# A change to a kernel

A Trainium2 kernel in raw Bass for eight cores. Each change is traced through the code before it is run; then its result is given, and at the end why.

## The inputs

From the reference program:

~~~python
D_MODEL = 1024
BATCH = 16
SEQ = 4096
DEPTH = 1
PLE_DIM = 256
CHUNK = 128
RET_HEADS = 4
RET_V_DIM = D_MODEL // RET_HEADS
RET_QK_DIM = RET_V_DIM // 2
RET_WIDTH = RET_HEADS * RET_V_DIM
SGU_GROUPS = 4
SGU_WIDTH = D_MODEL
SGU_GROUP_DIM = SGU_WIDTH // SGU_GROUPS
ROPE_BASE = 10000.0
NORM_EPS = 1e-6
GN_EPS = 1e-5
IN_SPLITS = (RET_HEADS * RET_QK_DIM, RET_HEADS * RET_QK_DIM, RET_WIDTH, RET_WIDTH,
             SGU_WIDTH, SGU_WIDTH, SGU_WIDTH, D_MODEL, D_MODEL)
IN_WIDTH = sum(IN_SPLITS)
kernel_name = 'hybrid_retention_sgu_block'
def setup_inputs(seed: int = 0) -> dict:
    key = jax.random.key(seed)
    ks = jax.random.split(key, 13)
    f32 = jnp.float32
    nrm = lambda k, shape, scale: jax.random.normal(k, shape, f32) * scale
    return {
        'x': jax.random.normal(ks[0], (BATCH, SEQ, D_MODEL), f32),
        'p': jax.random.normal(ks[1], (DEPTH, BATCH, SEQ, PLE_DIM), f32),
        'w_in': nrm(ks[2], (DEPTH, D_MODEL, IN_WIDTH), D_MODEL ** -0.5),
        'w_ret_out': nrm(ks[3], (DEPTH, RET_WIDTH, D_MODEL), RET_WIDTH ** -0.5),
        'w_sgu_out': nrm(ks[4], (DEPTH, SGU_WIDTH, D_MODEL), SGU_WIDTH ** -0.5),
        'w_out': nrm(ks[5], (DEPTH, D_MODEL, D_MODEL), D_MODEL ** -0.5),
        'sgu_ws': nrm(ks[6], (DEPTH, SGU_GROUPS, CHUNK, CHUNK), CHUNK ** -0.5),
        'sgu_bs': 1.0 + nrm(ks[7], (DEPTH, SGU_GROUPS, CHUNK), 0.01),
        'w_ple_gate': nrm(ks[8], (DEPTH, D_MODEL, D_MODEL), D_MODEL ** -0.5),
        'w_ple_proj': nrm(ks[9], (DEPTH, PLE_DIM, D_MODEL), PLE_DIM ** -0.5),
        'g_mixer': 1.0 + nrm(ks[10], (DEPTH, D_MODEL), 0.05),
        'g_ple': 1.0 + nrm(ks[11], (DEPTH, D_MODEL), 0.05),
        'g_final': 1.0 + nrm(ks[12], (D_MODEL,), 0.05),
    }
~~~

## The kernel

This version passes the check below. Parts that the changes do not touch are left out, as marked.

~~~python
import numpy as np
from contextlib import ExitStack
import concourse.bass as bass
import concourse.mybir as mybir
from concourse.bass_utils import run_bass_kernel_spmd
F32 = mybir.dt.float32
BF16 = mybir.dt.bfloat16
AF = mybir.ActivationFunctionType
ALU = mybir.AluOpType
N_CORES = 8
D = 1024
SEQ = 4096
TOK = 2 * SEQ
ST = 512
NST = TOK // ST
NCH = ST // 128
PLE = 256
NBLK = 24
NRING = 4
NORM_EPS = 1e-6
GN_EPS = 1e-5
OFF_Q, OFF_K, OFF_V, OFF_RG, OFF_SU, OFF_SV, OFF_SG, OFF_MR, OFF_MS = 0, 512, 1024, 2048, 3072, 4096, 5120, 6144, 7168
B_Q, B_K, B_SV, B_SU, B_SG, B_V, B_RG = 0, 1, 2, 4, 6, 8, 10
B_MR0, B_MS0, B_MR1, B_MS1, B_RO1, B_SO1, B_RO0, B_SO0 = 12, 13, 14, 15, 16, 17, 18, 19
B_WO, B_PG = 20, 22
C_DT, C_XI, C_ZF, C_GF, C_GMIX, C_GPLE, C_END = 0, 512, 1024, 1536, 2560, 2568, 2576
W_MASK, W_WST, W_END = 0, 128, 640
MG_PLAN = [(0, 0), (1, 0), (0, 4), (1, 4)]
OR_ORDER = (6, 7, 0, 1, 2, 3)
def v3(ap, a, b):
    return ap.rearrange("p (a b) -> p a b", a=a, b=b)
def psum_groups(nst):
# ... lines 33 to 35 left out
    def take(name):
        nonlocal n
        out.append((name, (0, 5, 6, 7)[n % 4] if ret else n % 8))
        n += 1
# ... lines 40 to 88 left out
        for kind, c in (("d", 0), ("d", 1), ("t", 0), ("d", 2), ("t", 1), ("d", 3), ("t", 2), ("e", 0),
                        ("t", 3), ("e", 1), ("e", 2), ("e", 3)):
# ... lines 91 to 101 left out
def psum_table(nst):
    used = [0] * 8
    table = {}
    for name, k in psum_groups(nst):
        table[name] = (k, used[k])
        used[k] += 1
    return table
def block_last_group(s, b):
    if b < B_SV:
        return ("qk", s, 3, b - B_Q)
    if b < B_SU:
        return ("sv", s, 3, b - B_SV)
    if b < B_SG:
        return ("su", s, 4 * (b - B_SU) + 3)
    if b < B_V:
        return ("sg", s, 4 * (b - B_SG) + 3)
    if b < B_RG:
        return ("v", s, 3, b - B_V)
    if b < B_MR0:
        return ("rg", s, 3, b - B_RG)
    if b < B_RO1:
        return ("mg", s, (b - B_MR0) % 2, 4 * ((b - B_MR0) // 2) + 3)
    if b < B_WO:
        return (("or", "os")[(b - B_RO1) % 2], s, 7 - 4 * ((b - B_RO1) // 2))
    if b < B_PG:
        return ("d", s, 3, b - B_WO)
    return ("eg", s, 3, b - B_PG)
def build_program(decay, nst=NST):
    nc = bass.Bass("TRN2", target_bir_lowering=False)
    x_d = nc.dram_tensor("x", [TOK, D], F32, kind="ExternalInput").ap()
    p_d = nc.dram_tensor("p", [TOK, PLE], F32, kind="ExternalInput").ap()
    wall_d = nc.dram_tensor("wall", [NBLK, 128, 8, 512], F32, kind="ExternalInput").ap()
    wpp_d = nc.dram_tensor("wpp", [128, 2, 1024], F32, kind="ExternalInput").ap()
    cpack_d = nc.dram_tensor("cpack", [128, C_END], F32, kind="ExternalInput").ap()
    wspack_d = nc.dram_tensor("wspack", [128, W_END], F32, kind="ExternalInput").ap()
    cstab_d = nc.dram_tensor("cstab", [8, 128, 3 * 4 * 64], F32, kind="ExternalInput").ap()
    ident_d = nc.dram_tensor("ident", [128, 128], F32, kind="ExternalInput").ap()
    bs2_d = nc.dram_tensor("bs2", [2, 512], F32, kind="ExternalInput").ap()
    out_d = nc.dram_tensor("out", [TOK, D], F32, kind="ExternalOutput").ap()
    wsc_d = nc.dram_tensor("wsc", [NBLK, 128, 8, 512], BF16, kind="Internal").ap()
    with ExitStack() as es:
        E = es.enter_context
        def sb(name, shape, dt):
            return E(nc.sbuf_tensor(name, shape, dt))
        def sem(name):
            return E(nc.semaphore(name))
        def sems(name, n):
            return [sem(f"{name}{i}") for i in range(n)]
        cpk = sb("cpk", [128, C_END], F32)
        ident = sb("identb", [128, 128], BF16)
        wsT = sb("wsT", [128, 512], BF16)
        ones2 = sb("ones2", [2, 128], BF16)
        browr = sb("browr", [2, 4, 512], BF16)
        mh = sb("mh", [128, 8], F32)
        wpp = sb("wppb", [128, 2, 1024], BF16)
        ring = sb("ring", [128, NRING, 8 * 512], BF16)
        Fp = sb("Fp", [128, 4, 1024], F32)
        F2 = sb("F2", [128, 4, 512], F32)
        Xr = sb("Xr", [128, 4, 1024], F32)
        Hp = sb("Hp", [128, 5, 1024], BF16)
        Bp = sb("Bp", [128, 2, 512], BF16)
        sigl = sb("sigl", [128, 8, 512], BF16)
        junk = sb("junk", [128, 1024], BF16)
        hT = sb("hT", [128, 2, 8 * 512], BF16)
        vbuf = sb("vbuf", [128, 4, 1024], BF16)
        gu = sb("gu", [128, 8, 512], BF16)
        qkT = sb("qkT", [128, 8, 512], BF16)
        qxT = sb("qxT", [128, 4, 512], BF16)
# ... lines 170 to 177 left out
        PT = sb("pT", [128, 3, 256], BF16)
        CS = sb("cs", [128, 2, 768], F32)
# ... lines 180 to 187 left out
        bank = [E(nc.psum_tensor(f"bank{i}", [128, 512], F32)) for i in range(8)]
        U = psum_table(nst)
        bank_full = sems("bank_full", 8)
        bank_evac = sems("bank_evac", 8)
        x_in = sems("x_in", 4)
        xr_in = sems("xr_in", 4)
        xr_out = sems("xr_out", 4)
        p_in = sems("p_in", 3)
        cs_in = sems("cs_in", 2)
        ring_in = sems("ring_in", NRING)
        ring_cast = sems("ring_cast", NRING)
        wsc_out = sems("wsc_out", NBLK)
        bs_in, id_in, ws_in, cpk_in, wpp_in = sem("bs_in"), sem("id_in"), sem("ws_in"), sem("cpk_in"), sem("wpp_in")
        const_pool = sem("const_pool")
        const_dve = sem("const_dve")
        a_h, sq_done = sem("a_h"), sem("sq_done")
        ms_done = sem("ms_done")
        a_rstd, d_rstd, e_rstd, sv_rstd, ret_rstd = (sem("a_rstd"), sem("d_rstd"), sem("e_rstd"), sem("sv_rstd"),
                                                     sem("ret_rstd"))
        kz_done, xadd_done, state_zero = sem("kz_done"), sem("xadd_done"), sem("state_zero")
        rope_done, sv_stats, sv_aggr, sv_eps, svn_done = (sem("rope_done"), sem("sv_stats"), sem("sv_aggr"),
                                                          sem("sv_eps"), sem("svn_done"))
        gated, state_done, rt_stats, rt_aggr, ret_eps, rgs_done = (sem("gated"), sem("state_done"), sem("rt_stats"),
                                                                   sem("rt_aggr"), sem("ret_eps"), sem("rgs_done"))
        merged_done, xo_done = sem("merged_done"), sem("xo_done")
        def full(*name):
            k, n = U[name]
            return bank_full[k], n + 1
        def evac(*name):
            k, n = U[name]
            return bank_evac[k], n + 1
        def bankof(*name):
            return bank[U[name][0]]
        def slot_in(s, b):
            k = b % NRING
            if s == 0:
                return ring_cast[k], 16 * (b // NRING + 1)
            return ring_in[k], 16 * ((s - 1) * (NBLK // NRING) + b // NRING + 1)
        def blk(b):
            return v3(ring[:, b % NRING], 8, 512)
        def hTv(s):
            return v3(hT[:, s % 2], 8, 512)
        def sq(kind, s, c):
            first = 4 + 12 * s + (4 if s + 1 < nst else 0)
            return sq_done, {"a": c if s == 0 else 4 + 12 * (s - 1) + c, "d": first + c, "e": first + 4 + c}[kind] + 1
        def cs4(s):
            return CS[:, s % 2].rearrange("p (t c f) -> p t c f", t=3, c=4, f=64)
        def chunk(c):
            return slice(c * 128, (c + 1) * 128)
        def half(hf):
            return slice(hf * 512, (hf + 1) * 512)
        DTm = cpk[:, C_DT:C_XI]
        XIm = v3(cpk[:, C_XI:C_ZF], 4, 128)
        ZFm = cpk[:, C_ZF:C_GF]
        GFm = cpk[:, C_GF:C_GMIX]
        GMIX = cpk[:, C_GMIX:C_GPLE]
        GPLE = cpk[:, C_GPLE:C_END]
        bs2, hi2f, lo2f, hi2 = F2[0:2, 0, :], F2[0:2, 1, :], F2[0:2, 2, :], Bp[0:2, 0, :]
        wsp = Fp[:, 0, :]
        def hp_h(s, c):
            return Hp[:, (20 * s + c) % 5]
        def hp_rot(s, c):
            return Hp[:, (20 * s + 4 + c) % 5]
        def hp_rgs(s, c):
            return Hp[:, (20 * s + 8 + 2 * c) % 5]
        def hp_rn(s, c):
            return Hp[:, (20 * s + 9 + 2 * c) % 5]
        def hp_x1(s, c):
            return Hp[:, (20 * s + 20 + c) % 5]
        block = E(nc.Block())
        @block.tensor
        def _(h):
            def claim(*name):
                k, n = U[name]
                if n > 0:
                    h.wait_ge(bank_evac[k], n)
                return bank[k][:]
            def done(ins, *name):
                ins.then_inc(bank_full[U[name][0]], 1)
            def proj(name, s, c, b):
                hv = hTv(s)
                w = blk(b)
                if c == 0:
                    h.wait_ge(*slot_in(s, b))
                o = claim(*name)
                for kt in range(8):
                    ins = h.matmul(o, lhsT=hv[:, kt, chunk(c)], rhs=w[:, kt, :], start=(kt == 0), stop=(kt == 7))
                done(ins, *name)
            def projT(name, src, b, m):
                w = blk(b)
                o = claim(*name)
                for kt in range(8):
                    ins = h.matmul(o, lhsT=w[:, kt, chunk(m)], rhs=src[:, kt, :], start=(kt == 0), stop=(kt == 7))
                done(ins, *name)
            def transposes(name, src, n):
                pb = claim(*name).bitcast(BF16)
                for k in range(n):
                    ins = h.transpose(out=pb[:, chunk(k)], in_=src[:, chunk(k)], identity=ident[:])
                done(ins, *name)
            def a_tr(s, c):
                h.wait_ge(a_h, 4 * s + c + 1)
                transposes(("at", s, c), hp_h(s, c), 8)
            def ret_s(s, c):
                o = claim("rs", s, c)
                for hd in range(4):
                    ins = h.matmul(o[:, chunk(hd)], lhsT=qkT[:, 4 + hd, chunk(c)], rhs=qkT[:, hd, chunk(c)], start=True, stop=True)
                done(ins, "rs", s, c)
            def ret_a(s, c):
                o = [claim("rr", s, c, 0), claim("rr", s, c, 1)]
                h.wait_ge(*evac("rs", s, c))
                if s % 8 == 0 and c == 0:
                    h.wait_ge(state_zero, 2 * (s // 8) + 2)
# ... lines 300 to 318 left out
            def ret_t(s, c):
                h.wait_ge(*evac("rr", s, c, 1))
                transposes(("rt", s, c), hp_rn(s, c), 8)
            def outp_s(s, dt):
                b = B_SO1 if dt >= 4 else B_SO0
                if dt % 4 == 0:
                    h.wait_ge(*slot_in(s, b))
                projT(("os", s, dt), gu, b, dt % 4)
            def outp_r(s, dt):
                b = B_RO1 if dt >= 4 else B_RO0
                if dt % 4 == 0:
                    h.wait_ge(*slot_in(s, b))
                if dt == 4:
                    for c in range(NCH):
                        h.wait_ge(*evac("rt", s, c))
                projT(("or", s, dt), retT, b, dt % 4)
            def d_st(s, c):
                for hf in range(2):
                    w = blk(B_WO + hf)
                    if c == 0:
                        h.wait_ge(*slot_in(s, B_WO + hf))
                        h.wait_ge(merged_done, 8 * s + 8)
                    o = claim("d", s, c, hf)
                    for kt in range(8):
                        ins = h.matmul(o, lhsT=mergedT[:, kt, chunk(c)], rhs=w[:, kt, :], start=(kt == 0), stop=(kt == 7))
                    done(ins, "d", s, c, hf)
            def d_tr(s, c):
                h.wait_ge(*evac("d", s, c, 0))
                h.wait_ge(*evac("d", s, c, 1))
                transposes(("dt", s, c), hp_x1(s, c), 8)
                i = 4 * s + c
                h.wait_ge(p_in[i % 3], 16 * (i // 3 + 1))
                transposes(("pt", s, c), Pb[:, i % 3], 2)
            def e_st(s, c):
                i = 4 * s + c
                h1 = v3(H1T[:, i % 3], 8, 128)
                pt = v3(PT[:, i % 3], 2, 128)
                h.wait_ge(*evac("dt", s, c))
                h.wait_ge(*evac("pt", s, c))
                for hf in range(2):
                    w = blk(B_PG + hf)
# ... lines 360 to 374 left out
            for s in range(nst):
                nxt = s + 1 < nst
                hv = hTv(s)
                for c in range(NCH):
                    h.wait_ge(*evac("at", s, c))
                    for j in range(2):
                        proj(("qk", s, c, j), s, c, B_Q + j)
# ... lines 382 to 384 left out
                for dt in range(8):
                    if dt % 4 == 0:
                        h.wait_ge(*slot_in(s, B_SU + dt // 4))
                    projT(("su", s, dt), hv, B_SU + dt // 4, dt % 4)
                for dt in range(8):
                    if dt % 4 == 0:
                        h.wait_ge(*slot_in(s, B_SG + dt // 4))
                    projT(("sg", s, dt), hv, B_SG + dt // 4, dt % 4)
                for c in range(NCH):
                    h.wait_ge(rope_done, 4 * s + c + 1)
                    transposes(("qt", s, c), hp_rot(s, c), 8)
                if s == 0:
                    h.wait_ge(const_pool, 2)
                    h.wait_ge(const_dve, 6)
                h.wait_ge(svn_done, 4 * s + 4)
                for dt in range(8):
                    g = dt // 2
                    o = claim("mix", s, dt)
                    h.matmul(o, lhsT=ones2[0:2, :], rhs=browr[0:2, g, :], start=True, stop=False)
                    for c in range(NCH):
                        ins = h.matmul(o[:, chunk(c)], lhsT=vbuf[:, c, chunk(dt)], rhs=wsT[:, chunk(g)], start=False,
                                       stop=(c == NCH - 1))
                    done(ins, "mix", s, dt)
                for c in range(NCH):
                    for hf in range(2):
                        proj(("v", s, c, hf), s, c, B_V + hf)
                for c in range(NCH):
                    for hf in range(2):
                        proj(("rg", s, c, hf), s, c, B_RG + hf)
                for c in range(NCH):
                    h.wait_ge(*evac("qt", s, c))
                    for hf in range(2):
                        h.wait_ge(*evac("v", s, c, hf))
                ret_s(s, 0)
                for c in range(NCH):
# ... lines 420 to 429 left out
                for dt in range(8):
                    h.wait_ge(*evac("mix", s, dt))
                outp_s(s, 4)
                outp_s(s, 5)
# ... lines 434 to 458 left out
        def _(h):
            squares = [0]
            def square(src, st):
                if squares[0] > 0:
                    h.wait_ge(sq_done, squares[0])
                h.activation(out=junk[:], in_=src, func=AF.Square, accum_out=st[:, 0:1]).then_inc(sq_done, 1)
                squares[0] += 1
            def a_sq(s, c):
                h.wait_ge(x_in[c], 16 * (s + 1))
                square(Fp[:, c], st_a[:, c])
            def a_cp(s, c):
                h.wait_ge(a_rstd, 4 * s + c + 1)
                if s > 0:
                    h.wait_ge(*full("rt", s - 1, 3))
                h.activation(out=hp_h(s, c), in_=Fp[:, c], func=AF.Copy, scale=st_a[:, c, 1:2]).then_inc(a_h, 1)
            def est(s, c):
                h.wait_ge(d_rstd, 4 * s + c + 1)
                for hf in range(2):
                    h.wait_ge(*full("eg", s, c, hf))
                    i = 2 * (4 * s + c) + hf
                    if i >= 4:
                        h.wait_ge(xadd_done, i - 3)
                    k, _ = U[("eg", s, c, hf)]
                    h.activation(out=F2[:, i % 4], in_=bank[k][:], func=AF.Sigmoid, scale=st_d[:, c, 1:2]).then_inc(bank_evac[k], 1)
            def est_tail(s, c):
                i = 4 * s + c
                h.wait_ge(xadd_done, 2 * i + 2)
                square(Xr[:, c], st_e[:, c])
            def evict(name, out, func):
                k, _ = U[name]
                h.wait_ge(*full(*name))
                h.activation(out=out, in_=bank[k][:], func=func).then_inc(bank_evac[k], 1)
            def ret_t(s, c):
                k, _ = U[("rt", s, c)]
                h.wait_ge(*full("rt", s, c))
                h.activation(out=retT[:, :, chunk(c)], in_=v3(bank[k][:].bitcast(BF16), 8, 128), func=AF.Copy).then_inc(bank_evac[k], 1)
            for c in range(NCH):
                a_sq(0, c)
            for c in range(NCH):
                a_cp(0, c)
            for s in range(nst):
# ... lines 500 to 508 left out
                for dt in range(8):
                    if dt >= 2:
                        h.wait_ge(gated, 8 * s + dt - 1)
                    elif s > 0:
                        h.wait_ge(*full("rr", s - 1, 3, 1))
                    evict(("sg", s, dt), Bp[:, dt % 2], AF.Silu)
                h.wait_ge(*full("mix", s, 7))
                for c in range(NCH):
                    for hf in range(2):
# ... lines 518 to 539 left out
                def d_sq(c):
                    h.wait_ge(*evac("d", s, c, 0))
                    h.wait_ge(*evac("d", s, c, 1))
                    square(Xr[:, c], st_d[:, c])
                for c in range(NCH):
# ... lines 545 to 554 left out
        def _(h):
            def a_tr(s, c):
                k, _ = U[("at", s, c)]
                h.wait_ge(*full("at", s, c))
                if s >= 2 and c == 0:
                    h.wait_ge(*full("mg", s - 2, 1, 7))
                h.tensor_tensor(out=hTv(s)[:, :, chunk(c)], in0=v3(bank[k][:].bitcast(BF16), 8, 128),
                                in1=GMIX.unsqueeze(2).to_broadcast([128, 8, 128]), op=ALU.mult).then_inc(bank_evac[k], 1)
            def qk(s, c):
                t4 = cs4(s)
# ... lines 565 to 574 left out
                for j in range(2):
                    k, _ = U[("qk", s, c, j)]
                    xv = bank[k][:].rearrange("p (h t f) -> p h t f", h=4, t=2, f=64)
                    hs = slice(4 * j, 4 * j + 4)
                    h.wait_ge(*full("qk", s, c, j))
                    h.tensor_tensor(out=tav[:, hs], in0=xv, in1=cosb, op=ALU.mult)
                    h.tensor_tensor(out=tbv[:, hs, 0, :], in0=xv[:, :, 1, :], in1=nsin, op=ALU.mult)
                    h.tensor_tensor(out=tbv[:, hs, 1, :], in0=xv[:, :, 0, :], in1=psin, op=ALU.mult).then_inc(bank_evac[k], 1)
                h.wait_ge(*evac("qk", s, c, 0))
                h.wait_ge(*evac("qk", s, c, 1))
                h.tensor_tensor(out=hp_rot(s, c), in0=Fp[:, (2 * c) % 4], in1=Fp[:, (2 * c + 1) % 4], op=ALU.add).then_inc(rope_done, 1)
            def qk_tr(s, c):
                k, _ = U[("qt", s, c)]
                tp = v3(bank[k][:].bitcast(BF16), 8, 128)
                h.wait_ge(*full("qt", s, c))
                h.tensor_copy(out=qkT[:, :, chunk(c)], in_=tp)
                h.tensor_tensor(out=qxT[:, :, chunk(c)], in0=tp[:, 0:4, :], in1=XIm, op=ALU.mult).then_inc(bank_evac[k], 1)
            def sv(s, c):
                i = 4 * s + c
                for hf in range(2):
                    h.wait_ge(*evac("sv", s, c, hf))
                    h.bn_stats(out=sv12[:, c, hf * 6:(hf + 1) * 6], in_=Fp[:, c, half(hf)]).then_inc(sv_stats, 1)
                h.wait_ge(sv_stats, 2 * i + 2)
                h.bn_aggr(out=st_sv[:, c, 0:2], in_=sv12[:, c, :].rearrange("p (a b) -> p a b", a=2, b=6)).then_inc(sv_aggr, 1)
                h.wait_ge(sv_aggr, i + 1)
                h.tensor_scalar(out=st_sv[:, c, 2:3], in0=st_sv[:, c, 1:2], scalar1=GN_EPS, scalar2=None, op0=ALU.add).then_inc(sv_eps, 1)
                h.wait_ge(sv_rstd, i + 1)
                if s > 0 and c == 0:
                    h.wait_ge(*full("rk", s - 1, 3, 1))
                h.tensor_scalar(out=vbuf[:, c, :], in0=Fp[:, c], scalar1=st_sv[:, c, 0:1], scalar2=st_sv[:, c, 3:4],
                                op0=ALU.subtract, op1=ALU.mult).then_inc(svn_done, 1)
            def sg(s, dt):
                h.wait_ge(*evac("su", s, dt))
                h.wait_ge(*evac("sg", s, dt))
                h.tensor_tensor(out=gu[:, dt, :], in0=gu[:, dt, :], in1=Bp[:, dt % 2], op=ALU.mult).then_inc(gated, 1)
            def mix(s, dt):
                k, _ = U[("mix", s, dt)]
                h.wait_ge(gated, 8 * s + dt + 1)
                h.wait_ge(*full("mix", s, dt))
                h.tensor_tensor(out=gu[:, dt, :], in0=bank[k][:], in1=gu[:, dt, :], op=ALU.mult).then_inc(bank_evac[k], 1)
            def ret_s(s, c):
                k, _ = U[("rs", s, c)]
                h.wait_ge(*full("rs", s, c))
                if c >= 2:
                    h.wait_ge(*full("rr", s, c - 2, 1))
                h.tensor_tensor(out=Bp[:, c % 2], in0=bank[k][:], in1=DTm, op=ALU.mult).then_inc(bank_evac[k], 1)
            def ret_a(s, c):
                i = 4 * s + c
                kr = [U[("rr", s, c, 0)][0], U[("rr", s, c, 1)][0]]
                kk = [U[("rk", s, c, 0)][0], U[("rk", s, c, 1)][0]]
                par = c % 2
                if s % 8 == 0 and c == 0:
                    h.wait_ge(state_zero, 2 * (s // 8) + 2)
                for hd in range(4):
# ... lines 629 to 631 left out
                    ins = h.scalar_tensor_tensor(out=state32[:, hs], in0=state32[:, hs], scalar=float(decay[hd]),
                                                 in1=bank[kk[hd // 2]][:, (hd % 2) * 256:(hd % 2 + 1) * 256], op0=ALU.mult, op1=ALU.add)
                    if hd % 2:
                        ins.then_inc(bank_evac[kk[hd // 2]], 1)
                h.wait_ge(*evac("rk", s, c, 0))
                h.wait_ge(*evac("rk", s, c, 1))
                h.tensor_copy(out=state_bf[:], in_=state32[:]).then_inc(state_done, 1)
                src = [bank[kr[hd // 2]][:, (hd % 2) * 256:(hd % 2 + 1) * 256] for hd in range(4)]
                for hd in range(4):
                    ins = h.bn_stats(out=rt24[:, par, hd * 6:(hd + 1) * 6], in_=src[hd])
                ins.then_inc(rt_stats, 1)
                h.wait_ge(rt_stats, i + 1)
                for hd in range(4):
                    ins = h.bn_aggr(out=st_mv[:, c, 2 * hd:2 * hd + 2], in_=rt24[:, par, hd * 6:(hd + 1) * 6].unsqueeze(1))
                ins.then_inc(rt_aggr, 1)
                mv2 = st_mv[:, c].rearrange("p (h t) -> p h t", h=4, t=2)
                h.wait_ge(rt_aggr, i + 1)
                h.tensor_scalar(out=st_rs[:, c, 0:4], in0=mv2[:, :, 1], scalar1=GN_EPS, scalar2=None, op0=ALU.add).then_inc(ret_eps, 1)
                h.wait_ge(*evac("rg", s, c, 1))
                h.wait_ge(ret_rstd, i + 1)
                for hd in range(4):
                    hs = slice(hd * 256, (hd + 1) * 256)
                    ins = h.tensor_scalar(out=hp_rgs(s, c)[:, hs], in0=rg[:, c, hs], scalar1=st_rs[:, c, 4 + hd:5 + hd], scalar2=None,
                                          op0=ALU.mult)
                ins.then_inc(rgs_done, 1)
                h.wait_ge(rgs_done, i + 1)
                for hd in range(4):
                    hs = slice(hd * 256, (hd + 1) * 256)
                    ins = h.scalar_tensor_tensor(out=hp_rn(s, c)[:, hs], in0=src[hd], scalar=st_mv[:, c, 2 * hd:2 * hd + 1],
                                                 in1=hp_rgs(s, c)[:, hs], op0=ALU.subtract, op1=ALU.mult)
                    if hd % 2:
                        ins.then_inc(bank_evac[kr[hd // 2]], 1)
            f2 = {}
            order = [("b", 4), ("b", 5), ("b", 6), ("a", 4), ("a", 5), ("a", 6)]
            for dt in OR_ORDER[1:]:
                order += [("b", dt), ("a", dt)]
            merged_at = {dt: i + 1 for i, dt in enumerate((4, 5) + OR_ORDER)}
            for i, key in enumerate(order):
                f2[key] = i % 4, merged_at[order[i - 4][1]] if i >= 4 else 0
            def f2_slot(s, kind, dt):
                i, merged = f2[(kind, dt)]
                if merged:
                    h.wait_ge(merged_done, 8 * s + merged)
                elif s > 0:
                    h.wait_ge(xadd_done, 8 * s)
                return F2[:, i]
            def os_(s, dt):
                k, _ = U[("os", s, dt)]
                sig = sigl[:, 4 + dt, :] if dt < 4 else mergedT[:, dt, :]
                h.wait_ge(*evac("mg", s, 1, dt))
                h.wait_ge(*full("os", s, dt))
                h.tensor_tensor(out=f2_slot(s, "b", dt), in0=bank[k][:], in1=sig, op=ALU.mult).then_inc(bank_evac[k], 1)
            def or_(s, i, dt):
                k, _ = U[("or", s, dt)]
                sig = sigl[:, dt, :] if dt < 4 else mergedT[:, dt - 4, :]
                a_, b_ = f2_slot(s, "a", dt), F2[:, f2[("b", dt)][0]]
                h.wait_ge(*evac("mg", s, 0, dt))
                h.wait_ge(*full("or", s, dt))
                h.tensor_tensor(out=a_, in0=bank[k][:], in1=sig, op=ALU.mult).then_inc(bank_evac[k], 1)
                h.wait_ge(*evac("or", s, dt))
                h.tensor_tensor(out=mergedT[:, dt, :], in0=a_, in1=b_, op=ALU.add).then_inc(merged_done, 1)
            def dst(s, c):
                h.wait_ge(xr_in[c], 16 * (s + 1))
                for hf in range(2):
                    k, _ = U[("d", s, c, hf)]
                    h.wait_ge(*full("d", s, c, hf))
                    h.tensor_tensor(out=hp_x1(s, c)[:, half(hf)], in0=bank[k][:], in1=Xr[:, c, half(hf)], op=ALU.add)
                    h.tensor_tensor(out=Xr[:, c, half(hf)], in0=bank[k][:], in1=Xr[:, c, half(hf)], op=ALU.add).then_inc(bank_evac[k], 1)
            def d_tr(s, c):
                i = 4 * s + c
                k, _ = U[("dt", s, c)]
                h.wait_ge(*full("dt", s, c))
                if i >= 3:
                    h.wait_ge(*full("ep", (i - 3) // 4, (i - 3) % 4, 1))
                h.tensor_tensor(out=v3(H1T[:, i % 3], 8, 128), in0=v3(bank[k][:].bitcast(BF16), 8, 128),
                                in1=GPLE.unsqueeze(2).to_broadcast([128, 8, 128]), op=ALU.mult).then_inc(bank_evac[k], 1)
                k, _ = U[("pt", s, c)]
                h.wait_ge(*full("pt", s, c))
                h.tensor_copy(out=v3(PT[:, i % 3], 2, 128), in_=v3(bank[k][:].bitcast(BF16)[:, 0:256], 2, 128)).then_inc(bank_evac[k], 1)
            def est(s, c):
                for hf in range(2):
                    i = 2 * (4 * s + c) + hf
                    k, _ = U[("ep", s, c, hf)]
                    h.wait_ge(*evac("eg", s, c, hf))
                    h.wait_ge(*full("ep", s, c, hf))
                    h.tensor_tensor(out=F2[:, i % 4], in0=bank[k][:], in1=F2[:, i % 4], op=ALU.mult).then_inc(bank_evac[k], 1)
            def est_tail(s, c):
                i = 4 * s + c
                h.wait_ge(e_rstd, i + 1)
                h.scalar_tensor_tensor(out=Xr[:, c], in0=Xr[:, c], scalar=st_e[:, c, 1:2], in1=GFm, op0=ALU.mult, op1=ALU.mult).then_inc(xo_done, 1)
            h.wait_ge(ws_in, 16)
            h.tensor_tensor(out=v3(wsT[:], 4, 128), in0=v3(wsp[:, W_WST:W_END], 4, 128),
                            in1=wsp[:, W_MASK:W_WST].unsqueeze(1).to_broadcast([128, 4, 128]), op=ALU.mult).then_inc(const_dve, 1)
            h.wait_ge(bs_in, 16)
            h.tensor_copy(out=hi2, in_=bs2).then_inc(const_dve, 1)
            h.wait_ge(const_dve, 2)
            h.tensor_copy(out=hi2f, in_=hi2).then_inc(const_dve, 1)
            h.wait_ge(const_dve, 3)
            h.tensor_tensor(out=lo2f, in0=bs2, in1=hi2f, op=ALU.subtract).then_inc(const_dve, 1)
            br4 = browr[:].rearrange("p g (r i) -> p g r i", r=4, i=128)
            h.wait_ge(const_dve, 4)
            h.tensor_copy(out=br4, in_=v3(lo2f, 4, 128).unsqueeze(2).to_broadcast([2, 4, 4, 128])).then_inc(const_dve, 1)
            h.wait_ge(const_dve, 5)
            h.tensor_copy(out=br4[0:1], in_=v3(hi2[0:1, :], 4, 128).unsqueeze(2).to_broadcast([1, 4, 4, 128])).then_inc(const_dve, 1)
            h.wait_ge(cpk_in, 16)
            for c in range(NCH):
                a_tr(0, c)
            for s in range(nst):
                nxt = s + 1 < nst
                for c in range(NCH):
                    qk(s, c)
                for c in range(NCH):
                    sv(s, c)
                for dt in range(8):
                    sg(s, dt)
                for c in range(NCH):
                    qk_tr(s, c)
                for dt in range(8):
                    mix(s, dt)
                ret_s(s, 0)
                for c in range(NCH):
# ... lines 753 to 785 left out
        def _(h):
            steps = [0]
            def rstd(st, kind, s, c, out_sem):
                h.wait_ge(*sq(kind, s, c))
                h.tensor_scalar(out=st[:, 1:2], in0=st[:, 0:1], scalar1=1.0 / D, scalar2=NORM_EPS, op0=ALU.mult,
                                op1=ALU.add).then_inc(ms_done, 1)
                steps[0] += 1
                h.wait_ge(ms_done, steps[0])
                h.tensor_tensor(out=st[:, 1:2], in0=st[:, 1:2], in1=mh[:, 0:1], op=ALU.pow).then_inc(out_sem, 1)
            def cast_load(b):
                k = b % NRING
                if b >= NRING:
                    h.wait_ge(*full(*block_last_group(0, b - NRING)))
                    h.wait_ge(wsc_out[b - NRING], 16)
                h.dma_start(out=v3(ring[:, k], 8, 512), in_=wall_d[b, :, :, :]).then_inc(ring_cast[k], 16)
            loads = [0]
            def release(s, n):
                if s == 0:
                    for _ in range(n):
                        if loads[0] < NBLK:
                            cast_load(loads[0])
                            loads[0] += 1
            def load_p(s, c):
                i = 4 * s + c
                if i >= 3:
                    h.wait_ge(*full("pt", (i - 3) // 4, (i - 3) % 4))
                h.dma_start(out=Pb[:, i % 3], in_=p_d[128 * i:128 * (i + 1), :]).then_inc(p_in[i % 3], 16)
            def est(s, c):
                for hf in range(2):
                    i = 2 * (4 * s + c) + hf
                    h.wait_ge(*evac("ep", s, c, hf))
                    h.tensor_tensor(out=Xr[:, c, half(hf)], in0=Xr[:, c, half(hf)], in1=F2[:, i % 4], op=ALU.add).then_inc(xadd_done, 1)
            def est_tail(s, c):
                i = 4 * s + c
                rstd(st_e[:, c], "e", s, c, e_rstd)
                h.wait_ge(xo_done, i + 1)
                h.dma_start(out=out_d[128 * i:128 * (i + 1), :], in_=Xr[:, c]).then_inc(xr_out[c], 16)
            h.dma_start(out=ident[:], in_=ident_d[:, :]).then_inc(id_in, 16)
            h.memset(ones2[:], 1.0).then_inc(const_pool, 1)
            h.memset(mh[:], -0.5).then_inc(const_pool, 1)
            release(0, NRING)
            h.dma_start(out=wpp[:], in_=wpp_d[:, :, :]).then_inc(wpp_in, 16)
            h.wait_ge(const_pool, 2)
            for c in range(NCH):
                rstd(st_a[:, c], "a", 0, c, a_rstd)
            h.wait_ge(cpk_in, 16)
            for s in range(nst):
                nxt = s + 1 < nst
                if s > 0:
                    h.wait_ge(*full("rk", s - 1, 3, 1))
                for c in range(NCH):
                    h.wait_ge(rope_done, 4 * s + c + 1)
                    h.tensor_tensor(out=kz[:, c, :], in0=hp_rot(s, c)[:, 512:1024], in1=ZFm, op=ALU.mult).then_inc(kz_done, 1)
                release(s, 2)
                for c in range(NCH):
                    i = 4 * s + c
                    h.wait_ge(sv_eps, i + 1)
                    h.tensor_tensor(out=st_sv[:, c, 3:4], in0=st_sv[:, c, 2:3], in1=mh[:, 0:1], op=ALU.pow).then_inc(sv_rstd, 1)
                release(s, 10)
                if s % 8 == 0:
                    if s > 0:
                        h.wait_ge(state_done, 4 * s)
                        h.wait_ge(*full("rr", s - 1, 3, 1))
                    h.memset(state32[:], 0.0).then_inc(state_zero, 1)
                    h.memset(state_bf[:], 0.0).then_inc(state_zero, 1)
                for c in range(NCH):
                    i = 4 * s + c
                    h.wait_ge(ret_eps, i + 1)
                    h.tensor_tensor(out=st_rs[:, c, 4:8], in0=st_rs[:, c, 0:4], in1=mh[:, 0:4], op=ALU.pow).then_inc(ret_rstd, 1)
                    release(s, 1)
                for c in range(3):
                    load_p(s, c)
                if nxt:
                    for c in range(NCH):
                        rstd(st_a[:, c], "a", s + 1, c, a_rstd)
                release(s, 4)
                for c in range(NCH):
                    rstd(st_d[:, c], "d", s, c, d_rstd)
# ... lines 864 to 876 left out
        def _(h):
            def load_x(s, c):
                if c == 0:
                    if s >= 2:
                        h.wait_ge(rope_done, 4 * (s - 1))
                    h.dma_start(out=CS[:, s % 2], in_=cstab_d[s % 8, :, :]).then_inc(cs_in[s % 2], 16)
                i = 4 * s + c
                if s > 0:
                    h.wait_ge(svn_done, 4 * (s - 1) + c + 1)
                elif c == 0:
                    h.wait_ge(const_dve, 1)
                h.dma_start(out=Fp[:, c], in_=x_d[128 * i:128 * (i + 1), :]).then_inc(x_in[c], 16)
            def load_xr(s, c):
                i = 4 * s + c
                if s > 0:
                    h.wait_ge(xr_out[c], 16 * s)
                h.dma_start(out=Xr[:, c], in_=x_d[128 * i:128 * (i + 1), :]).then_inc(xr_in[c], 16)
            loads = [0]
            def release(n):
                for _ in range(n):
                    i = loads[0]
                    if i >= nst * NBLK:
                        return
                    loads[0] += 1
                    s, b = i // NBLK, i % NBLK
                    k = b % NRING
                    if s == 0:
                        h.wait_ge(ring_cast[k], 16 * (b // NRING + 1))
                        h.dma_start(out=wsc_d[b, :, :, :], in_=v3(ring[:, k], 8, 512)).then_inc(wsc_out[b], 16)
                    else:
                        if s == 1:
                            h.wait_ge(wsc_out[b], 16)
                            h.wait_ge(wsc_out[(b - NRING) % NBLK], 16)
                        j = i - NRING
                        h.wait_ge(*full(*block_last_group(j // NBLK, j % NBLK)))
                        h.dma_start(out=v3(ring[:, k], 8, 512), in_=wsc_d[b, :, :, :]).then_inc(ring_in[k], 16)
            h.dma_start(out=bs2, in_=bs2_d[:, :]).then_inc(bs_in, 16)
            h.dma_start(out=wsp[:, 0:W_END], in_=wspack_d[:, :]).then_inc(ws_in, 16)
            for c in range(NCH):
                load_x(0, c)
            h.dma_start(out=cpk[:], in_=cpack_d[:, :]).then_inc(cpk_in, 16)
            release(NRING)
            for s in range(nst):
                release(12)
                if s + 1 < nst:
                    for c in range(NCH):
                        load_x(s + 1, c)
                release(4)
                for c in range(NCH):
                    load_xr(s, c)
                release(8)
            for c in range(NCH):
                h.wait_ge(xr_out[c], 16 * nst)
        build_program.sbuf_left = nc.sbuf_bytes_remaining
    return nc
def _module_constants():
# ... lines 933 to 939 left out
    DT = np.ascontiguousarray((dec * scale).transpose(2, 0, 1)).reshape(128, 512).astype(f32)
    zeta = np.exp((127.0 - idx)[:, None] * log_g[None, :])
    xi = np.exp((idx + 1.0)[:, None] * log_g[None, :]) * scale
    XI = np.broadcast_to(xi.T.reshape(1, 512), (128, 512)).astype(f32)
    ZF = np.repeat(zeta, 128, axis=1).astype(f32)
    decay = np.exp(128.0 * log_g).astype(f32)
    maskT = (idx[None, :] >= idx[:, None]).astype(f32)
    half = 64
    inv = np.power(10000.0, -(np.arange(half, dtype=f64) / half))
    ang = np.arange(SEQ, dtype=f64)[:, None] * inv[None, :]
    cos = np.cos(ang)
    sin = np.sin(ang)
    tab = np.stack([cos, sin, -sin], 0).reshape(3, 8, 4, 128, half)
    cstab = np.ascontiguousarray(tab.transpose(1, 3, 0, 2, 4)).reshape(8, 128, 3 * 4 * half).astype(f32)
    return DT, XI, ZF, decay, maskT, cstab
def _blockify(w, col0):
    return np.ascontiguousarray(w[:, col0:col0 + 512].reshape(8, 128, 512).transpose(1, 0, 2))
_CACHE = {}
_NST = NST
def kernel(x, p, w_in, w_ret_out, w_sgu_out, w_out, sgu_ws, sgu_bs, w_ple_gate, w_ple_proj, g_mixer, g_ple, g_final):
# ... lines 960 to 968 left out
    ws = np.asarray(sgu_ws, dtype=f32)[0]
    bs = np.asarray(sgu_bs, dtype=f32)[0]
    gm = np.asarray(g_mixer, dtype=f32)[0]
    gp = np.asarray(g_ple, dtype=f32)[0]
# ... lines 973 to 979 left out
    for i, (w, c0) in enumerate(order):
        wall[i] = _blockify(w, c0)
    wpp = np.ascontiguousarray(w_pp.reshape(2, 128, 1024).transpose(1, 0, 2))
    cpack = np.empty((128, C_END), dtype=f32)
    cpack[:, C_DT:C_XI] = DT
    cpack[:, C_XI:C_ZF] = XI
    cpack[:, C_ZF:C_GF] = ZF
    cpack[:, C_GF:C_GMIX] = np.broadcast_to(gf[None, :], (128, D))
    wspack = np.empty((128, W_END), dtype=f32)
    wspack[:, W_MASK:W_WST] = maskT
    wspack[:, W_WST:W_END] = ws.transpose(2, 0, 1).reshape(128, 512)
    cpack[:, C_GMIX:C_GPLE] = gm.reshape(8, 128).T
    cpack[:, C_GPLE:C_END] = gp.reshape(8, 128).T
    bs2 = np.ascontiguousarray(np.broadcast_to(bs.reshape(1, 512), (2, 512))).astype(f32)
    ident = np.eye(128, dtype=f32)
    key = ("prog", _NST)
    if key not in _CACHE:
        _CACHE[key] = build_program(decay, nst=_NST)
    nc = _CACHE[key]
    xs = x.reshape(N_CORES, TOK, D)
    ps = p.reshape(N_CORES, TOK, PLE)
    in_maps = []
    for i in range(N_CORES):
        in_maps.append({"x": xs[i], "p": ps[i], "wall": wall, "wpp": wpp, "cpack": cpack, "wspack": wspack, "cstab": cstab,
                        "ident": ident, "bs2": bs2})
    res = run_bass_kernel_spmd(nc, in_maps, core_ids=list(range(N_CORES)))
    out = np.stack([np.asarray(r["out"], dtype=f32) for r in res.results], 0)
    return out.reshape(16, SEQ, D)
~~~

## The check

Each version is built for the chip and then run in the instruction-level simulator with its race detector on. The run must end, and the outputs must be finite and agree with the reference within bounds. A version can fail by a data race, a semaphore race, a deadlock, NaN or inf, wrong values, a read of memory that it has not written, or a refusal by the build. The simulator fills memory that was never written with NaN and refuses most reads of bytes that still belong to an earlier tile.

## Change 1, to the kernel above

~~~diff
--- before.py
+++ after.py
@@ -136,7 +136,7 @@
     wspack_d = nc.dram_tensor("wspack", [128, W_END], F32, kind="ExternalInput").ap()
     cstab_d = nc.dram_tensor("cstab", [8, 128, 3 * 4 * 64], F32, kind="ExternalInput").ap()
     ident_d = nc.dram_tensor("ident", [128, 128], F32, kind="ExternalInput").ap()
-    bs2_d = nc.dram_tensor("bs2", [2, 512], F32, kind="ExternalInput").ap()
+    bsb_d = nc.dram_tensor("bsb", [128, 512], F32, kind="ExternalInput").ap()
     out_d = nc.dram_tensor("out", [TOK, D], F32, kind="ExternalOutput").ap()
     wsc_d = nc.dram_tensor("wsc", [NBLK, 128, 8, 512], BF16, kind="Internal").ap()
     with ExitStack() as es:
@@ -150,8 +150,7 @@
         cpk = sb("cpk", [128, C_END], F32)
         ident = sb("identb", [128, 128], BF16)
         wsT = sb("wsT", [128, 512], BF16)
-        ones2 = sb("ones2", [2, 128], BF16)
-        browr = sb("browr", [2, 4, 512], BF16)
+        browb = sb("browb", [128, 4, 128], F32)
         mh = sb("mh", [128, 8], F32)
         wpp = sb("wppb", [128, 2, 1024], BF16)
         ring = sb("ring", [128, NRING, 8 * 512], BF16)
@@ -200,6 +199,7 @@
         bs_in, id_in, ws_in, cpk_in, wpp_in = sem("bs_in"), sem("id_in"), sem("ws_in"), sem("cpk_in"), sem("wpp_in")
         const_pool = sem("const_pool")
         const_dve = sem("const_dve")
+        biased, mixed = sem("biased"), sem("mixed")
         a_h, sq_done = sem("a_h"), sem("sq_done")
         ms_done = sem("ms_done")
         a_rstd, d_rstd, e_rstd, sv_rstd, ret_rstd = (sem("a_rstd"), sem("d_rstd"), sem("e_rstd"), sem("sv_rstd"),
@@ -242,7 +242,6 @@
         GFm = cpk[:, C_GF:C_GMIX]
         GMIX = cpk[:, C_GMIX:C_GPLE]
         GPLE = cpk[:, C_GPLE:C_END]
-        bs2, hi2f, lo2f, hi2 = F2[0:2, 0, :], F2[0:2, 1, :], F2[0:2, 2, :], Bp[0:2, 0, :]
         wsp = Fp[:, 0, :]
         def hp_h(s, c):
             return Hp[:, (20 * s + c) % 5]
@@ -394,16 +393,13 @@
                     h.wait_ge(rope_done, 4 * s + c + 1)
                     transposes(("qt", s, c), hp_rot(s, c), 8)
                 if s == 0:
-                    h.wait_ge(const_pool, 2)
-                    h.wait_ge(const_dve, 6)
+                    h.wait_ge(const_dve, 1)
                 h.wait_ge(svn_done, 4 * s + 4)
                 for dt in range(8):
-                    g = dt // 2
                     o = claim("mix", s, dt)
-                    h.matmul(o, lhsT=ones2[0:2, :], rhs=browr[0:2, g, :], start=True, stop=False)
                     for c in range(NCH):
-                        ins = h.matmul(o[:, chunk(c)], lhsT=vbuf[:, c, chunk(dt)], rhs=wsT[:, chunk(g)], start=False,
-                                       stop=(c == NCH - 1))
+                        ins = h.matmul(o[:, chunk(c)], lhsT=vbuf[:, c, chunk(dt)], rhs=wsT[:, chunk(dt // 2)], start=True,
+                                       stop=True)
                     done(ins, "mix", s, dt)
                 for c in range(NCH):
                     for hf in range(2):
@@ -611,7 +607,10 @@
                 k, _ = U[("mix", s, dt)]
                 h.wait_ge(gated, 8 * s + dt + 1)
                 h.wait_ge(*full("mix", s, dt))
-                h.tensor_tensor(out=gu[:, dt, :], in0=bank[k][:], in1=gu[:, dt, :], op=ALU.mult).then_inc(bank_evac[k], 1)
+                h.tensor_tensor(out=bank[k][:], in0=bank[k][:], in1=gu[:, dt, :], op=ALU.mult).then_inc(mixed, 1)
+                h.wait_ge(mixed, 8 * s + dt + 1)
+                h.wait_ge(biased, 8 * s + dt + 1)
+                h.tensor_tensor(out=gu[:, dt, :], in0=bank[k][:], in1=F2[:, dt % 4], op=ALU.add).then_inc(bank_evac[k], 1)
             def ret_s(s, c):
                 k, _ = U[("rs", s, c)]
                 h.wait_ge(*full("rs", s, c))
@@ -672,8 +671,8 @@
                 i, merged = f2[(kind, dt)]
                 if merged:
                     h.wait_ge(merged_done, 8 * s + merged)
-                elif s > 0:
-                    h.wait_ge(xadd_done, 8 * s)
+                else:
+                    h.wait_ge(*evac("mix", s, 4 + i))
                 return F2[:, i]
             def os_(s, dt):
                 k, _ = U[("os", s, dt)]
@@ -722,17 +721,6 @@
             h.wait_ge(ws_in, 16)
             h.tensor_tensor(out=v3(wsT[:], 4, 128), in0=v3(wsp[:, W_WST:W_END], 4, 128),
                             in1=wsp[:, W_MASK:W_WST].unsqueeze(1).to_broadcast([128, 4, 128]), op=ALU.mult).then_inc(const_dve, 1)
-            h.wait_ge(bs_in, 16)
-            h.tensor_copy(out=hi2, in_=bs2).then_inc(const_dve, 1)
-            h.wait_ge(const_dve, 2)
-            h.tensor_copy(out=hi2f, in_=hi2).then_inc(const_dve, 1)
-            h.wait_ge(const_dve, 3)
-            h.tensor_tensor(out=lo2f, in0=bs2, in1=hi2f, op=ALU.subtract).then_inc(const_dve, 1)
-            br4 = browr[:].rearrange("p g (r i) -> p g r i", r=4, i=128)
-            h.wait_ge(const_dve, 4)
-            h.tensor_copy(out=br4, in_=v3(lo2f, 4, 128).unsqueeze(2).to_broadcast([2, 4, 4, 128])).then_inc(const_dve, 1)
-            h.wait_ge(const_dve, 5)
-            h.tensor_copy(out=br4[0:1], in_=v3(hi2[0:1, :], 4, 128).unsqueeze(2).to_broadcast([1, 4, 4, 128])).then_inc(const_dve, 1)
             h.wait_ge(cpk_in, 16)
             for c in range(NCH):
                 a_tr(0, c)
@@ -821,11 +809,10 @@
                 h.wait_ge(xo_done, i + 1)
                 h.dma_start(out=out_d[128 * i:128 * (i + 1), :], in_=Xr[:, c]).then_inc(xr_out[c], 16)
             h.dma_start(out=ident[:], in_=ident_d[:, :]).then_inc(id_in, 16)
-            h.memset(ones2[:], 1.0).then_inc(const_pool, 1)
             h.memset(mh[:], -0.5).then_inc(const_pool, 1)
             release(0, NRING)
             h.dma_start(out=wpp[:], in_=wpp_d[:, :, :]).then_inc(wpp_in, 16)
-            h.wait_ge(const_pool, 2)
+            h.wait_ge(const_pool, 1)
             for c in range(NCH):
                 rstd(st_a[:, c], "a", 0, c, a_rstd)
             h.wait_ge(cpk_in, 16)
@@ -841,6 +828,14 @@
                     i = 4 * s + c
                     h.wait_ge(sv_eps, i + 1)
                     h.tensor_tensor(out=st_sv[:, c, 3:4], in0=st_sv[:, c, 2:3], in1=mh[:, 0:1], op=ALU.pow).then_inc(sv_rstd, 1)
+                if s == 0:
+                    h.wait_ge(bs_in, 16)
+                for dt in range(8):
+                    h.wait_ge(gated, 8 * s + dt + 1)
+                    if dt >= 4:
+                        h.wait_ge(*evac("mix", s, dt - 4))
+                    h.tensor_tensor(out=v3(F2[:, dt % 4], NCH, 128), in0=v3(gu[:, dt, :], NCH, 128),
+                                    in1=browb[:, dt // 2].unsqueeze(1).to_broadcast([128, NCH, 128]), op=ALU.mult).then_inc(biased, 1)
                 release(s, 10)
                 if s % 8 == 0:
                     if s > 0:
@@ -910,7 +905,7 @@
                         j = i - NRING
                         h.wait_ge(*full(*block_last_group(j // NBLK, j % NBLK)))
                         h.dma_start(out=v3(ring[:, k], 8, 512), in_=wsc_d[b, :, :, :]).then_inc(ring_in[k], 16)
-            h.dma_start(out=bs2, in_=bs2_d[:, :]).then_inc(bs_in, 16)
+            h.dma_start(out=browb[:].rearrange("p g i -> p (g i)"), in_=bsb_d[:, :]).then_inc(bs_in, 16)
             h.dma_start(out=wsp[:, 0:W_END], in_=wspack_d[:, :]).then_inc(ws_in, 16)
             for c in range(NCH):
                 load_x(0, c)
@@ -990,7 +985,7 @@
     wspack[:, W_WST:W_END] = ws.transpose(2, 0, 1).reshape(128, 512)
     cpack[:, C_GMIX:C_GPLE] = gm.reshape(8, 128).T
     cpack[:, C_GPLE:C_END] = gp.reshape(8, 128).T
-    bs2 = np.ascontiguousarray(np.broadcast_to(bs.reshape(1, 512), (2, 512))).astype(f32)
+    bsb = np.ascontiguousarray(np.broadcast_to(bs.reshape(1, 512), (128, 512))).astype(f32)
     ident = np.eye(128, dtype=f32)
     key = ("prog", _NST)
     if key not in _CACHE:
@@ -1001,7 +996,7 @@
     in_maps = []
     for i in range(N_CORES):
         in_maps.append({"x": xs[i], "p": ps[i], "wall": wall, "wpp": wpp, "cpack": cpack, "wspack": wspack, "cstab": cstab,
-                        "ident": ident, "bs2": bs2})
+                        "ident": ident, "bsb": bsb})
     res = run_bass_kernel_spmd(nc, in_maps, core_ids=list(range(N_CORES)))
     out = np.stack([np.asarray(r["out"], dtype=f32) for r in res.results], 0)
     return out.reshape(16, SEQ, D)
~~~

### Trace

1. The hunks, in order.
 - DRAM input: `bs2` [2,512] becomes `bsb` [128,512].
 - SBUF: `ones2` and `browr` go; `browb` [128,4,128] F32 comes.
 - Semaphores: `biased` and `mixed` are added.
 - The aliases `bs2, hi2f, lo2f, hi2` over F2 and Bp go.
 - Tensor, mix loop: the wait becomes `const_dve` 1, the bias matmul goes, and each chunk matmul has `start=True, stop=True`.
 - Vector, `mix`: two steps, a product in place in PSUM, then an add of `F2[:, dt % 4]`.
 - Vector, `f2_slot`: the wait on `xadd_done` 8s becomes `evac("mix", s, 4 + i)`.
 - Vector setup: five bias instructions go, with the waits on `bs_in` and on `const_dve` 2 to 5.
 - GpSimd setup: one memset goes; the `const_pool` wait is 1.
 - GpSimd loop: eight products into F2 are inserted between the `sv_rstd` loop and `release(s, 10)`.
 - Sync: the bias DMA now targets `browb`.
 - Host: `bsb` is broadcast to 128 rows and put in the input map.

2. Names and space. `browb` takes 4*128*4 = 2048 bytes per partition. The removed pair took 256 + 4096 = 4352, so the total shrinks. The sync queue writes `browb` as `p (g i)`, 512 columns, and GpSimd waits `h.wait_ge(bs_in, 16)` at s = 0 before its first read. Host and DRAM names agree (`"bsb": bsb`). No unwritten read arises here.

3. Operands. The GpSimd product reads `gu` (BF16, SBUF) and `browb` (F32, SBUF) and writes F2 (F32, SBUF); no PSUM is involved, which the Trainium skill's PSUM page would forbid for that engine. The first new Vector instruction writes `bank[k][:]`, F32, a 4-byte dtype, with one PSUM input and one SBUF input. The second has the same input split. Shapes: `v3(F2[:, dt % 4], 4, 128)` is [128,4,128], `gu` likewise, and `browb[:, dt // 2]` is [128,128] broadcast over the chunks. These are legal.

4. The mix matmuls. Does `start=True` on each of four chunks in one bank damage earlier chunks? A start clears written-bits over the bank, not data, and none of the four accumulates, since each has `start=True, stop=True` and its own 128 columns. The data stay. `wsT` comes from the first Vector instruction, which increments `const_dve` to 1, so `h.wait_ge(const_dve, 1)` covers it.

5. Arithmetic of the split. The old result was (mix + bias) * gu. The new one is mix*gu + bias*gu, with bias indexed by group `dt // 2` and position within the chunk, as the old `browr[0:2, g, :]` was. For dt = 5 that is group 2 in both. The values agree up to rounding.

6. Ordering of `mix` on Vector. The add reads the bank just written, and waits `mixed` at 8s+dt+1, which is its own instruction's count. It waits `biased` at 8s+dt+1, which also puts GpSimd's read of `gu[:, dt]` before the write of `gu[:, dt]`. For dt = 0, s = 0 both are 1. The bank is still owned by the mix group, as `bank_evac` is incremented only by the add. No race is found.

7. F2 reuse. For dt = 4 GpSimd waits `evac("mix", s, 0)`, so slot 0 has been read. Does s = 1, dt = 0 overwrite something still read? The last readers of F2 in the previous supertile are GpSimd's own `xadd_done` additions; its `est_tail` waits, in `rstd`, for ACT's square, which itself waits for `xadd_done`; where the elided part calls `est` is not shown. On Vector, `f2_slot` gives slots 0 to 3 to ("b",4), ("b",5), ("b",6), ("a",4), each waiting `evac("mix", s, 4 + i)`, the last reader of slot i. The wait matches the slot.

8. Added GpSimd instructions and their neighbours. In s = 0 the queue order is: `release(0, NRING)`, the four `rstd`, the `kz` loop, `release(s, 2)`, four `sv_rstd` steps, the new loop, then `release(s, 10)`. The new loop opens with `h.wait_ge(gated, 8 * s + dt + 1)`, that is `gated` 1 at s = 0, dt = 0. What must run for `gated` to reach 1?
 - Vector `sg(0, 0)` waits `evac("su", 0, 0)` and `evac("sg", 0, 0)`, then increments `gated`.
 - `evac("sg", 0, 0)` comes from ACT's `evict(("sg", s, dt), Bp[:, dt % 2], AF.Silu)`, which waits `full("sg", 0, 0)`.
 - `full("sg", 0, 0)` comes from Tensor's `projT(("sg", s, dt), hv, B_SG + dt // 4, dt % 4)`, preceded at dt = 0 by `h.wait_ge(*slot_in(s, B_SG + dt // 4))`.
 - B_SG = 6, so `slot_in(0, 6)` is k = 6 % 4 = 2, `ring_cast[2]` at 16*(6//4 + 1) = 32.

9. Who brings `ring_cast[2]` to 32? It is incremented by `cast_load(b)` with b % 4 = 2, on GpSimd: block 2 gives 16 and block 6 gives 32. GpSimd's `release` at s = 0 counts blocks: `release(0, NRING)` loads 0 to 3, and `release(s, 2)` loads 4 and 5. Block 6 is the first load of `release(s, 10)`, which stands behind the new wait. In the earlier text nothing between the `sv_rstd` loop and that release waited on `gated`, so block 6 could go out.

10. Can another queue supply block 6? At s = 0 the sync engine's `release` waits `ring_cast[k]` at 16*(b // NRING + 1) and copies the ring to `wsc_d`; it loads nothing into the ring. GpSimd's own totals are 4 + 2 + 10 + 4*1 + 4 = 24 = NBLK, so every block is accounted for by the printed calls, and a load of block 6 from an elided line would exceed that count. The GpSimd lines from its start to the insertion are printed without a gap.

11. Cycle at s = 0: GpSimd waits `gated` 1; Vector waits `evac("sg", 0, 0)`; ACT waits `full("sg", 0, 0)`; Tensor waits `ring_cast[2]` 32; that needs block 6, behind GpSimd's wait. The queues issue in order, so none can pass its wait. `gated` can have no earlier increment, since `sg` is its only printed source. In later supertiles `release` does nothing on GpSimd when s > 0, so the trouble is in s = 0 alone, and the program never gets past it.

12. Does anything fail before that point? The work ahead of it (norms, qk, sv, su) is touched only by the removed bias setup and the `const_pool` count. With one memset left, `const_pool` reaches 1, and `mh` is written before it. Any other wait on `const_pool` 2 or `const_dve` above 1 would be in left-out lines and is not assumed. `Bp[:, 0]` is no longer written in setup, which removes an ordering duty instead of adding one.

13. Weighing. The arithmetic, operands, F2 reuse and `gu` order hold on the printed lines. The wait on `gated` ahead of `release(s, 10)` closes a four-engine cycle in the first supertile on every schedule, and it is reached before any new product runs. The forecast is a hang in s = 0, with GpSimd stopped at `gated` 1 and Tensor at `ring_cast[2]` 32.

Verdict before the run: it deadlocks (chance of passing: 2 in 100).

### Result

The version deadlocked.

~~~text
DeadlockException: Deadlock detected!
simulate(): machine quiescent with 5 timeline(s) still parked — deadlock:
  Core 0: DVE waits for ACT, ACT waits for PE, PE waits for PL, PL waits for DVE.
  Core 0: DVE is stuck at I-23797 (EventSemaphore, just before kernel.py:605): bank_evac4 (Sem112) is 3 and must be >= 4. ACT I-20323 (Activation, kernel.py:486) would add 1, but comes 1 instruction after I-20322, where ACT is stuck; 252 more instructions would add to it.
  Core 0: ACT is stuck at I-20322 (EventSemaphore, just before kernel.py:486): bank_full4 (Sem104) is 3 and must be >= 4. PE I-314 (Matmult, kernel.py:279) would add 1, but comes 9 instructions after I-305, where PE is stuck; 252 more instructions would add to it.
  Core 0: PE is stuck at I-305 (EventSemaphore, just before kernel.py:279): ring_cast2 (Sem139) is 16 and must be >= 32. PL I-31399 (DMACopy, kernel.py:788) would add 16, but comes 22 instructions after I-31377, where PL is stuck; 4 more instructions would add to it.
  Core 0: PL is stuck at I-31377 (EventSemaphore, just before kernel.py:837): gated (Sem190) is 0 and must be >= 1. DVE I-23798 (TensorTensor, kernel.py:605) would add 1, but comes 1 instruction after I-23797, where DVE is stuck; 127 more instructions would add to it.
  Core 0: SP is stuck at I-33428 (EventSemaphore, just before kernel.py:900): ring_cast2 (Sem139) is 16 and must be >= 32. PL I-31399 (DMACopy, kernel.py:788) would add 16, but comes 22 instructions after I-31377, where PL is stuck; 4 more instructions would add to it.
~~~

## Trying a fix

Steps 8 to 11 found this fault: PL stops at `gated` 0 of 1 (kernel.py:837), and PE stops at `ring_cast2` 16 of 32. Blocks 6 and 7 must load before the loop; block 12 must stay behind it, because `v` needs banks that `mix` frees.

~~~diff
--- before.py
+++ after.py
@@ -829,4 +829,5 @@
                     h.wait_ge(sv_eps, i + 1)
                     h.tensor_tensor(out=st_sv[:, c, 3:4], in0=st_sv[:, c, 2:3], in1=mh[:, 0:1], op=ALU.pow).then_inc(sv_rstd, 1)
+                release(s, 2)
                 if s == 0:
                     h.wait_ge(bs_in, 16)
@@ -837,5 +838,5 @@
                     h.tensor_tensor(out=v3(F2[:, dt % 4], NCH, 128), in0=v3(gu[:, dt, :], NCH, 128),
                                     in1=browb[:, dt // 2].unsqueeze(1).to_broadcast([128, NCH, 128]), op=ALU.mult).then_inc(biased, 1)
-                release(s, 10)
+                release(s, 8)
                 if s % 8 == 0:
                     if s > 0:
~~~

Blocks 6 and 7 wait only on the `sv` groups and on the copies of blocks 2 and 3, so all eight `sg` groups can run and `gated` reaches 8. Blocks 8 to 15 follow the loop, and the total stays 24. The new risk is a fault that the hang hid: F2 reuse across supertiles, or a left-out line that relied on the removed setup. The printed waits order the F2 accesses, so a pass is likely. Chance of passing: 87 in 100.

The patched version passed the check.

The run confirms that blocks 6 and 7 ahead of the loop cure the deadlock; the patched version was not run on a chip. It keeps the change whole, but blocks 8 to 15 are now issued only after the eight products. That `v` needs banks freed by `mix`, and so that block 12 must follow the loop, rests on bank-order lines left out of `psum_groups`, and the F2 order across supertiles on left-out `est` calls; no run tested either alone.

## Why change 1 failed

The rule is in the code and the message: a queue does not pass its own wait, so every load that this queue issues and the awaited work needs has to stand before the wait. In the passing kernel no `gated` wait stood before `release(s, 10)`, so block 6 could go out. The wait is unsatisfiable by program order, so a chip would hang too (not run).

The trace in hindsight. The forecast was right, for the right cause. Steps 8 to 11 decided it, above all step 9: block 6 is the first load of `release(s, 10)`, behind the wait. The recounts of steps 2 and 10 hold: 2048 bytes in and 4352 out, and 4 + 2 + 10 + 4 + 4 = 24 blocks.

The patched version keeps the split arithmetic, the PSUM starts of step 4, the in-place product of step 6 and the F2 reuse of step 7, so the simulator accepts them; that settles nothing about a chip. Step 7 rested partly on the left-out calls of `est`, and step 12 on left-out waits.

To carry over. When a wait on another engine's progress is put into a queue that also issues weight loads, list the loads still behind it and check that the awaited work needs none of them, starting with the first supertile.
